# A change to a kernel

A Trainium2 kernel in raw Bass. Each change is traced through the code before it is run; then its result is given, and at the end why.

## The inputs

From the reference program:

~~~python
D_MODEL = 1024
BATCH = 1
SEQ = 1024
DEPTH = 1
MEM_LEN = 256
EXPAND = 2
D_MIX = EXPAND * D_MODEL
GLA_HEADS = 4
GLA_HEAD_K = 128
GLA_HEAD_V = 256
GLA_KEY_WIDTH = GLA_HEADS * GLA_HEAD_K
GLA_VAL_WIDTH = GLA_HEADS * GLA_HEAD_V
GLA_LOWRANK = 16
GLA_GATE_TAU = 16.0
HGRN_HEADS = 4
HGRN_HEAD_DIM = 128
HGRN_WIDTH = HGRN_HEADS * HGRN_HEAD_DIM
LB_FLOOR = 1e-30
XATTN_HEADS = 4
XATTN_HEAD_DIM = 128
XATTN_WIDTH = XATTN_HEADS * XATTN_HEAD_DIM
SPLIT_SIZES = (GLA_KEY_WIDTH, GLA_KEY_WIDTH, GLA_VAL_WIDTH, GLA_LOWRANK,
               HGRN_WIDTH, HGRN_WIDTH, HGRN_WIDTH,
               XATTN_WIDTH,
               D_MIX)
D_IN_PROJ = 6160
CHUNK = 16
NORM_EPS = 1e-6
GRID_W = 64
CTX_LEN = 256
N_MIXERS = 2
N_CONV_LAYERS = (DEPTH + N_MIXERS - 1) // N_MIXERS
N_DELTA_LAYERS = DEPTH // N_MIXERS
CONV_WIDTH = 31
DN_HEADS = 8
DN_HEAD_DIM = D_MODEL // DN_HEADS
DN_SHORT_CONV = 5
DN_CHUNK = 64
N_DIRS = 2
DN_QKV = 3 * D_MODEL
FFN_HIDDEN = 4 * D_MODEL
EPS = 1e-6
def setup_inputs(seed=0):
    out = dict(first_inputs(seed))
    for name, value in second_inputs(seed + 1).items():
        if name != "x":
            out[name + "_2"] = value
    return out
def setup_inputs(seed=0):
    import zlib
    import numpy as np
    out = dict(_drawn_inputs(seed))
    spreads = {}
    factors = {'gla_b_gate': 3.319,
     'norm1_g_2': 8.0,
     'norm2_g_2': 17.492,
     'final_g_2': 19.491,
     'conv_b_pw1_2': 8.0,
     'conv_b_dw_2': 8.0,
     'conv_ln_g_2': 23.051,
     'conv_ln_b_2': 23.63,
     'conv_b_pw2_2': 40.894}
    for name, (base, spread) in spreads.items():
        noise = np.random.default_rng([zlib.crc32(name.encode()), seed]).standard_normal(out[name].shape)
        drawn = base * np.exp(spread * noise) if base else spread * noise
        out[name] = __import__('jax').numpy.asarray(drawn.astype(out[name].dtype))
    for name, factor in factors.items():
        out[name] = (out[name] * factor).astype(out[name].dtype)
    return out
~~~

## The kernel

This version passes the check below. Parts that the changes do not touch are left out, as marked.

~~~python
from collections import Counter
from contextlib import ExitStack
import numpy as np
import concourse.bass as bass
from concourse import mybir
F32 = mybir.dt.float32
F32R = mybir.dt.float32r
U8 = mybir.dt.uint8
ALU = mybir.AluOpType
ACT = mybir.ActivationFunctionType
AXX = mybir.AxisListType.X
T = 1024
D = 1024
NT = T // 128
KT = D // 128
EPS = 1e-6
SCALE = 128.0 ** -0.5
FLOOR = 1e-30
SEG = 64
NSEG = T // SEG
TAPS = 31
PAD = TAPS // 2
SEGP = SEG + 2 * PAD
NG = 4
GT = 4
HG = 8
NH = 2 * GT
NW = 4
NM_ = 5
RATE = [0.78, 1.08, 1.5, 2.2, 0.85]
CROSS = (0.5, 0.9)
FORGET = (2.0, 3.0, 2.5)
WAIT = [4, 5, 3]
LAG = (0, 2, 4)
BY_POOL = ((0, 3, 5), (1, 5))
AHEAD_GROUPS = 4
COST = {"dve": {"glu": 0.7, "tap": 0.67, "taps_end": 0.7, "ysub": 0.7, "yadd": 0.66, "ln_r": 0.8, "z_mul": 0.7, "z_lo": 0.7, "pre": 0.75,
                "pw2": 0.75, "sq_add": 0.65, "sq_add3": 0.7, "m1_mul": 0.66, "m1_lo": 0.66, "m2_mul": 0.75, "m2_lo": 0.85, "hid_lo": 0.7,
                "w2_out": 0.75},
        "pool": {"ptap": 1.45, "split": 2.5}}
AHEAD = 2.5
POOL_LATE = 3.0
LATE, LATE_SQ, LATE_ROW = (6.0, 12.0), (1.5, 3.5), 3.0
MOD_LATE = 5.0
NMOD = 5
LAND = 3.0
TURN = 1.7
BY_DVE = 4
SKEW = (2, 4)
LATER = (2.5, 3.0, 3.0, 2.5)
PASS = 0.2133
WARM = 20
VECS = [("norm_w", 8), ("b_gate", 4), ("gla_nw", 2), ("lb", 4), ("hgrn_nw", 1), ("mem_nw", 8), ("x_nw", 1),
        ("fin_w", 8), ("c", 8), ("b_mod", 48), ("n1", 8), ("n2", 8), ("fin_g", 8), ("b_pw1", 16),
        ("w_dw", 8 * TAPS), ("b_dw", 8), ("ln_g", 8), ("ln_b", 8), ("b_pw2", 8)]
VOFF, _o = {}, 0
for _n, _c in VECS:
    VOFF[_n] = _o
    _o += _c
NV = _o
def unit_plan():
    plan = [("glr",)]
    for h in range(4):
        plan += [("gq", h), ("gk", h), ("gv", h, 0), ("gv", h, 1)]
        if h == 0:
            plan += [("mk", i) for i in range(4)] + [("mv", i) for i in range(4)]
    plan += [("hq", 0), ("hf", 0), ("hi", 0, 0), ("hi", 0, 1), ("xq", 0), ("hq", 1), ("hf", 1), ("xq", 1)]
    plan += [("hq", 2), ("hf", 2), ("hi", 1, 0), ("hi", 1, 1), ("hq", 3), ("hf", 3), ("xq", 2), ("xq", 3)]
    ahead = [("ahead", kind, f) for f in range(8) for kind in ("pa", "pg")]
    stage = [("gate", e) for e in range(6)]
    for g in range(NG):
        stage += [("wo", g, j) for j in range(4)] + [("gate", e) for e in range(4 * g + 6, min(4 * g + 10, 16))]
    for n, u in enumerate(stage):
        plan += [u] + (ahead[n // 2:n // 2 + 1] if n % 2 == 0 and n // 2 < 15 else [ahead[15]] if n == 1 else [])
    assert all(u in plan for u in ahead)
    for h in range(2):
        for f in range(8 - h):
            plan += [("pa", f, h), ("pg", f, h)]
    mlp = [[], []]
    for h in range(2):
        mlp[h] += [("w1", i, h) for i in range(GT)]
        for g in range(AHEAD_GROUPS):
            if g + 1 < AHEAD_GROUPS:
                mlp[h] += [("w1", (g + 1) * GT + i, h) for i in range(GT)]
            elif h:
                mlp[h] += [("w1", (g + 1) * GT + i, h) for i in range(GT)]
            mlp[h] += [("w2", g, j, h) for j in range(4)]
    plan += [("pw2", f, 0) for f in range(8)] + [("pa", 7, 1), ("pg", 7, 1)] + mlp[0]
    plan += [("pw2", f, 1) for f in range(8)] + [("w1", AHEAD_GROUPS * GT + i, 0) for i in range(GT)] + mlp[1]
    for g in range(AHEAD_GROUPS, HG):
        if g + 1 < HG:
            plan += [("w1", (g + 1) * GT + i, 2) for i in range(GT)]
        plan += [("w2", g, j, 2) for j in range(4)]
    return plan
UNITS = unit_plan()
BY_TOKENS = ("pa", "pg", "pw2", "w1", "w2")
def contents(unit):
    return unit[1:] if unit[0] == "ahead" else unit[:-1] if unit[0] in BY_TOKENS else unit
def is_ahead(unit):
    return unit[0] == "ahead"
def is_split(unit):
    return unit[0] in ("pa", "pg")
AHEAD_UNITS = [u[1:] for u in UNITS if is_ahead(u)]
WALL = list(dict.fromkeys(contents(u) for u in UNITS))
def is_last_square(which, f):
    return which >= 3 and f == 7
def leaves_psum(which, f):
    return which == 3 and f == 6
class Ring:
    def __init__(self, items):
        self.items, self.n = items, 0
class Plan:
    def __init__(self):
        self.order, self.nth, self.kinds = [], {}, Counter()
        self.use, self.uses, self.ended = {}, Counter(), {}
        self.square, self.before_mod, self.before_conv, self.after_conv = {}, None, {}, set()
        self.now = {"pe": 0.0, "dve": 0.0, "pool": 0.0}
    def piece(self, kind, *a):
        for eng in ("dve", "pool"):
            model = "sq_add3" if kind == "sq_add" and a[0] == 3 else kind
            if model in COST[eng]:
                self.now[eng] = max(self.now[eng], 0 if kind in ("tap", "ptap") else self.now["pe"]) + COST[eng][model]
        self.kinds[kind] += 1
        self.nth[(kind,) + a] = self.kinds[kind]
        self.order.append((kind,) + a)
    def take(self, ring, *name):
        bank = ring.items[ring.n % len(ring.items)]
        ring.n += 1
        self.uses[bank] += 1
        self.use[name] = (bank, self.uses[bank])
def make_plan():
    P = Plan()
    piece, take = P.piece, P.take
    G, S, O = Ring([0, 1, 2]), Ring([3, 4]), Ring([6, 7])
    n_units = len(UNITS)
# ... lines 136 to 140 left out
    def u_split():
# ... lines 142 to 144 left out
        if not is_split(UNITS[q]):
# ... lines 146 to 158 left out
    def u_advance(j):
        while loaded[0] < min(n_units, j + NW) and loaded[0] - NW in ended:
            u_load()
        u_splits(j)
    def u_get(*kind):
        while put:
            ended[put.pop()] = ("put_back",)
        while is_ahead(UNITS[at_unit[0]]):
# ... lines 167 to 172 left out
        assert UNITS[j] == kind, (UNITS[j], kind)
# ... lines 174 to 183 left out
    def after(us, *a):
        later(us, lambda: piece(*a))
# ... lines 186 to 224 left out
    def mixed_up_to(n):
        while len(bg) > n:
            step_in(bg)
# ... lines 228 to 248 left out
    def project(kind, out, n, before=None):
# ... lines 250 to 320 left out
    take(Ring([5]), "k_out", 0, 1)
# ... lines 322 to 329 left out
    S = Ring([3, 4, 5])
# ... lines 331 to 438 left out
    for h in range(4):
        if h:
            project(("gq", h), "q_out", h, lambda: mixed_up_to(1))
# ... lines 442 to 462 left out
    def recurrent(n):
        project(("hq", n - 4), "q_out", n, lambda: mixed_up_to(1))
        project(("hf", n - 4), "f_out", n)
        piece("forget_sig", n, 0)
        after(FORGET[0], "forget_sig", n, 1)
# ... lines 468 to 472 left out
    values(4, "hi", 0)
# ... lines 474 to 477 left out
    values(5, "hi", 1)
# ... lines 479 to 485 left out
            piece("oi_load", e)
    def gate_product(e, h):
        if h == 0:
            gate_unit[e] = u_get("gate", e)
        name = ("mix", e, h)
        take(ring[0], *name)
        gemm("proj", gate_unit[e], (name,), 8)
        if h:
            u_done(gate_unit[e], "mix", e, 1)
    def mix_out(e, h, first=True, split=True):
        if first:
            piece("mix_r", e, h)
        piece("mix", e, h)
        if split:
            mix_split(e, h)
    def mix_split(e, h):
        piece("mix_hi", e, h)
        if h and e >= 4:
            later(MOD_LATE, lambda: oi_load(e + 2))
        elif h and e < 2:
            later(MOD_LATE, lambda: oi_load(e + 4))
    def mixed(e):
        for h in range(2):
            gate_product(e, h)
            mix_out(e, h)
    mod = {"n": 0, "done": None}
    def mod_sum(least=1):
        if mod["done"] is None:
            return
        c, n = mod["done"]
        if n < least:
            mod["done"] = (c, n + 1)
            return
        mod["done"] = None
        take(S, "mod_sum", c)
        piece("mod_sum", c)
    def mods(n):
        mod_sum()
        for i in range(mod["n"], min(96, mod["n"] + n)):
            piece("mod", i)
            if i + NMOD < 96:
                after(MOD_LATE, "mod_load", i + NMOD)
            if i % 8 == 7:
                mod_sum(0)
                mod["done"] = (i // 8, 0)
        mod["n"] = min(96, mod["n"] + n)
    sq = {"n": 0, "late": [], "last": {}}
    def add_late():
        for a in sq["late"]:
            piece("sq_add", *a)
        sq["late"] = []
    def add_sq(which, f, h):
        if (which, h) not in sq["last"]:
            sq["last"][which, h] = f
            piece("sq_first", which, f, h)
            return
        i = 2 * h + sq["n"] % 2 if which == 3 else sq["n"] % 4
        sq["n"] += 1
        P.square[which, f, h] = (i, sq["last"].get(i))
        sq["last"][i] = (which, f, h)
        piece("sq", which, f, h)
        if which == 3 and f < 7:
            after(2.5, "sq_add", which, f, h)
        elif not is_last_square(which, f):
            sq["late"].append((which, f, h))
    def out_pair(what, out, g, j2, last, halves=((0, 1),), between=None):
        j = u_get(what, g, j2, *((2,) if what == "w2" else ()))
        for f in (2 * j2, 2 * j2 + 1):
            names = tuple((out, g, f, h) for h in range(2))
            for name in names:
                take(B, *name)
            gemm(what, j, names, 4, g, f)
            if f % 2:
                u_done(j, *names[1])
            for h in range(2):
                out_done(out, g, f, h, last)
    def out_done(out, g, f, h, last):
        piece(out, g, f, h)
        add_late()
        if last and not (out == "wo_out" and h and f > 1):
            for which in last:
                add_sq(which, f, h)
    def out_halves(what, out, g, last, between):
        js = [u_get(what, g, j2, *((2,) if what == "w2" else ())) for j2 in (1, 2, 3)]
        for h in range(2):
            for j, j2 in zip(js, (1, 2, 3)):
                for f in (2 * j2, 2 * j2 + 1):
                    name = (out, g, f, h)
                    take(B, *name)
                    gemm(what, j, (name,), 4, g, f)
                    out_done(out, g, f, h, last)
                if h:
                    u_done(j, out, g, 2 * j2 + 1, 1)
            if h == 0:
                between()
    def mix_pair(n):
        if n < 8:
            mix_out(n // 2, n % 2, False, False)
        if n:
            mix_split((n - 1) // 2, (n - 1) % 2)
    rate[0] = RATE[3]
    for h in range(2):
        gate_product(0, h)
    mixed_up_to(0)
    for i in range(4):
        piece("oi_load", i)
    gate_product(1, 0)
    for e, h in ((0, 0), (0, 1), (1, 0)):
        piece("mix_r", e, h)
    gate_product(1, 1)
    piece("mix_r", 1, 1)
    for e, h in ((2, 0), (2, 1), (3, 0)):
        gate_product(e, h)
        piece("mix_r", e, h)
    crossed_up_to(0)
    piece("silu_c")
    for n in range(5):
        later(TURN * n, lambda n=n: mix_pair(n))
    gate_product(3, 1)
    piece("mix_r", 3, 1)
    B = Ring([0, 1, 2, 3, 4])
    ring[0] = B
    gate_product(4, 0)
    drain()
    while sum(fin_n.values()) < sum(started.values()) or P.kinds["ot_store"] < P.kinds["turn_o"] or P.kinds["mix"] < 5:
        next_due()
    for n in range(5, 9):
        later(TURN * (n - 5), lambda n=n: mix_pair(n))
    P.before_mod = max((n for n in P.use if P.use[n][0] == 5), key=lambda n: P.use[n][1])
    for i in range(NMOD):
        piece("mod_load", i)
    for f in range(8):
        after(4.0 * f, "res_load", f)
    piece("mix_r", 4, 0)
    gate_product(4, 1)
    piece("mix_r", 4, 1)
    gate_product(5, 0)
    while P.kinds["mix_hi"] < 8:
        next_due()
    piece("mix_r", 5, 0)
    mix_out(4, 0, False)
    mods(NMOD)
    gate_product(5, 1)
    piece("mix_r", 5, 1)
    mix_out(4, 1, False)
    S = O
    def modulated(which, h):
        for k in range(8):
            piece(which + "_mul", h, k)
            if k:
                piece(which + "_lo", h, k - 1)
            piece(which + "_hi", h, k)
            if k == 7:
                piece(which + "_lo", h, k)
            yield
    def between_blocks(h):
        if h:
            for f in range(2, 8):
                for which in (1, 2):
                    add_sq(which, f, h)
                yield
# ... lines 647 to 661 left out
    for g in range(NG):
        if g < NG - 1:
            for j2 in range(4):
                out_pair("wo", "wo_out", g, j2, None)
                mods(NMOD)
# ... lines 667 to 673 left out
        for e in range(4 * g + 5, min(4 * g + 10, 16)):
# ... lines 675 to 677 left out
            elif e < 4 * g + 9:
                mixed(e)
                mods(NMOD)
            else:
                for h in range(2):
                    gate_product(e, h)
                    piece("mix_r", e, h)
                mods(NMOD)
# ... lines 686 to 688 left out
    B = Ring([(last + 1 + i) % 4 for i in range(4)])
    up_free = [True] * 10
    pace[0], window[0] = 0.2275, NW
# ... lines 692 to 710 left out
    def product(*kind):
        j = u_get(*kind)
        take(B, *kind)
        gemm("proj", j, (kind,), 8)
        u_done(j, *kind)
    def together(kinds, names):
        js = [u_get(*kind) for kind in kinds]
        for name in names:
            take(B, *name)
# ... lines 720 to 878 left out
    def hidden(i, *halves):
        j = u_get("w1", i, halves[0] if len(halves) == 1 else 2)
        names = tuple(("hid", i, h) for h in halves)
        for name in names:
            take(B, *name)
# ... lines 884 to 887 left out
    def half_group(g, h):
        for j2 in range(4):
            j = u_get("w2", g, j2, h)
            for f in (2 * j2, 2 * j2 + 1):
                name = ("w2_out", g, f, h)
                take(B, *name)
# ... lines 894 to 925 left out
    B = Ring([0, 1, 2, 3, 4, 5])
# ... lines 927 to 973 left out
    def wait_ge(self, sem, count):
        if self.seen.get(id(sem), 0) < count:
            self.eng.wait_ge(sem, count)
            self.seen[id(sem)] = count
def build_program(nc, wall, wmod, xT, memT, vecs, gup, ident_d, masks_d, out, oscr, parts):
    es = ExitStack()
    with es:
# ... lines 981 to 991 left out
        nth, use, ended = P.nth, P.use, P.ended
        sig = Signals(nc, es)
        BANKS = [es.enter_context(nc.psum_tensor(f"B{i}", [128, 512], F32))[:, :] for i in range(8)]
# ... lines 995 to 999 left out
        WH = take("WH", NW * 1024, F32R)
        wl0 = base[0]
        WL = take("WL", NW * 1024, F32R)
        RAW = at("RAW", NW * 1024, F32, wl0)
# ... lines 1004 to 1087 left out
        MX = [(at(f"MXH{i}", 1024, F32R, xo + (4 + 2 * i) * K4), at(f"MXL{i}", 1024, F32R, xo + (5 + 2 * i) * K4))
              for i in range(NM_)]
        MACC = [at(f"MACC{i}", 512, F32, xo + 14 * K4 + i * 2048) for i in range(2)]
        MRAW = at("MODRAW", NMOD * 512, F32, xo + 14 * K4 + 4096)
# ... lines 1092 to 1106 left out
        ACC[3] = at("ACC3", 512, F32, x0 + 17 * K2)
        UP = [at(f"UP{i}", UPW, F32, x0 + 18 * K2 + i * UPW * 4) for i in range(10)]
        PR = [at(f"PR{i}", 512, F32, o) for i, o in enumerate((x0 + 18 * K2 + 10 * UPW * 4, x0 + 19 * K2 + 10 * UPW * 4,
                                                              x0 + 15 * K2, hb0 + K2, hb0 + K4 + K2,
                                                              x0 + 21 * K2 + 10 * UPW * 4))]
        DGR = at("DGR", 512, F32, x0 + 20 * K2 + 10 * UPW * 4)
        SQ[3] = [at(f"SQ3{h}{i}", 512, F32, x0 + ((12, 23)[h] + i) * K2) for h in range(2) for i in range(2)]
        TN = [[at(f"TN{h}{i}", 512, F32, x0 + ((10, 25)[h] + i) * K2) for i in range(2)] for h in range(2)]
        DG3 = [at(f"DG3{h}", 512, F32, x0 + (14, 27)[h] * K2) for h in range(2)]
        HID = [[[at(f"HID{'HL'[part]}{i}{h}", 512, F32R, x0 + (h * 18 + 2 * i + part) * K2) for h in range(2)]
                for part in range(2)] for i in range(NH)]
        def acc_of(which, h):
            return BANKS[use["acc3", h][0]] if which == 3 else cut(ACC[which], h)
        def seg(b):
            return b.rearrange("p (s t) -> p s t", s=NSEG // 2)
        def up_of(f, h):
            return UP[(8 * h + f) % 10]
        def tap(f, h, k):
            return seg(up_of(f, h)[:, :])[:, :, k:k + SEG]
        def wcol(f, k):
            return vcol("w_dw", f * TAPS + k)
        FIN = [at(f"FIN{i}", 1024, F32, hb0 + i * K4) for i in range(8)]
        SQ[4] = [at(f"SQ4{i}", 512, F32, hb0 + i * 2048) for i in range(4)]
        ACC[4], DG4 = FIN[2], FIN[3]
        def slot(q):
            return slice(q % NW * 1024, q % NW * 1024 + 1024)
        raw_n, parts_n, at_slot = {}, {}, Counter()
        for q, u in enumerate(UNITS):
            kind = "parts" if is_split(u) else "raw"
            at_slot[kind, q % NW] += 1
            (parts_n if is_split(u) else raw_n)[q] = at_slot[kind, q % NW]
        back_n = {q: 1 + sum(is_ahead(UNITS[p]) for p in range(q % NW, q, NW)) for q, u in enumerate(UNITS) if is_ahead(u)}
        back_of = {u[1:]: q for q, u in enumerate(UNITS) if is_ahead(u)}
        def generation(j):
            return {"pa": 1, "pg": 1, "pw2": 2, "w1": 3}.get(UNITS[j][0], 0)
        ot_n = {}
        for p in P.order:
            if p[0] == "turn_o":
                ot_n[p[1:]] = len(ot_n)
        def mix_buf(e):
            return e if e < 4 else e % 2
        def mix_last(e):
            return e - 4 if e < 6 else e - 2
        def oi_n(e):
            return 1 if e < 4 else e // 2
        def wait_mix_hi(w, e, h):
            w.wait_ge(sig["mix_hi"], nth["mix_hi", e, h])
        def wait_mix_lo(w, e, h):
            if e < BY_DVE:
                w.wait_ge(sig["mix_lo_dve"], nth["mix_hi", e, h])
            else:
                w.wait_ge(sig["mix_lo"], nth["mix_hi", e, h] - 2 * BY_DVE)
        def e_tiles(e):
            n, f = (e // 2, e % 2) if e < 8 else (e - 4, 0)
            return [(n, hh, f) for hh in range(2)]
        fin_n = {p[1:]: i for i, p in enumerate(p for p in P.order if p[0] == "rms")}
        def wait_full(w, *name):
            b, i = use[name]
            w.wait_ge(full[b], i)
        def wait_taken(w, *name):
            b, i = use[name]
            w.wait_ge(taken[b], i)
        def wait_unit_read(w, q):
            name = ended[q]
            if is_ahead(UNITS[q]):
                w.wait_ge(sig[f"d_back{q % NW}"], 32 * back_n[q])
            elif name[0] == "mv_end" and name[1] < 3:
                w.wait_ge(sig["mv_unit"], name[1] + 1)
            else:
                wait_full(w, *(("mv_out", 1) if name[0] == "mv_end" else name))
        def wait_x_done(w):
            w.wait_ge(sig["x_lo"], 8)
            w.wait_ge(sig["x_add"], 7)
        def pe_program(pe):
            w = Waits(pe)
            def start(name, first=True):
                b, i = use[name]
                if first and i > 1:
                    w.wait_ge(taken[b], i - 1)
                if name in P.after_conv:
                    w.wait_ge(sig["taps_end"], P.kinds["taps_end"])
                return BANKS[b], full[b]
            def weights(j):
                if is_split(UNITS[j]):
                    w.wait_ge(sig[f"d_hi{j % NW}"], 16 * parts_n[j])
                else:
                    w.wait_ge(sig[f"w_hi{j % NW}"], raw_n[j])
                return WH[:, slot(j)], WL[:, slot(j)]
            def wait_low(j):
                if is_split(UNITS[j]):
                    w.wait_ge(sig[f"d_lo{j % NW}"], 16 * parts_n[j])
                else:
                    w.wait_ge(sig[f"w_lo{j % NW}"], raw_n[j])
# ... lines 1200 to 1208 left out
            def proj(j, k, nk, names, passes=(0, 1, 2)):
                hi, lo = weights(j)
                ks = slice(k * 128, k * 128 + 128)
                gen = generation(j)
                for n in passes:
                    a, part = ((hi, 0), (hi, 1), (lo, 0))[n]
# ... lines 1215 to 1244 left out
            def mk(h, k, j):
                bank, done = start(("mk_out", h), k == 0)
                hi, lo = weights(j)
                w.wait_ge(sig["m_lo"], k + 1)
                for n, (a, part) in enumerate(((hi, 0), (hi, 1), (lo, 0))):
# ... lines 1250 to 1255 left out
            def mv(k, m, j):
                bank, done = start(("mv_out", m), k == 0)
                hi, lo = weights(j)
                w.wait_ge(sig["m_lo"], k + 1)
                for n, (part, b) in enumerate(((0, hi), (1, hi), (0, lo))):
# ... lines 1261 to 1268 left out
            def values(v, hf, tl, k, j):
                bank, done = start(("v_out", v, hf), tl == 0 and k == 0)
                hi, lo = weights(j)
                t = 2 * hf + tl
                for n, (part, b) in enumerate(((0, hi), (1, hi), (0, lo))):
# ... lines 1274 to 1367 left out
            def pairs(j, k, f, names, rhs, wait_rhs):
                hi, lo = weights(j)
                ks = slice(k * 256 + f % 2 * 128, k * 256 + f % 2 * 128 + 128)
                for n, (a, part) in enumerate(((hi, 0), (hi, 1), (lo, 0))):
# ... lines 1372 to 1465 left out
        def wait_out_product(w):
            wait_full(w, "wo_out", 3, 7, 1)
            w.wait_ge(sig["mix_m"], nth["mix", 15, 1])
# ... lines 1469 to 1522 left out
        def square_ready(w, which, f, h):
            if which < 3:
                wait_taken(w, "wo_out", 3, f, h)
                w.wait_ge(sig["mix_m"], nth["mix", 15, 1])
# ... lines 1527 to 1536 left out
        def act_program(ac):
# ... lines 1538 to 1543 left out
            def split(q):
                w.wait_ge(sig[f"d_raw{q % NW}"], 16 * raw_n[q])
                if q >= NW:
                    wait_unit_read(w, q - NW)
                copy(WH[:, slot(q)], RAW[:, slot(q)]).then_inc(sig[f"w_hi{q % NW}"], 1)
# ... lines 1549 to 1668 left out
            def mod_load(i):
                if i < NMOD:
                    wait_mixers_done(w)
                else:
                    w.wait_ge(sig["mod"], i - NMOD + 1)
                ac.dma_start(MRAW[:, i % NMOD * 512:i % NMOD * 512 + 512], wmod[i, :, :]).then_inc(sig[f"d_mod{i % NMOD}"], 16)
            def mix(e, h):
                ga = GA[mix_buf(e)]
                wait_taken(w, "mix", e, h)
                ac.activation(cut(ga, h), cut(ga, h), ACT.Silu).then_inc(sig["mix_silu"], 1)
            def mix_hi(e, h):
                ga, m = GA[mix_buf(e)], e % NM_
                w.wait_ge(sig["mix_m"], nth["mix", e, h])
# ... lines 1682 to 1706 left out
            def m1_hi(h, k):
# ... lines 1708 to 1711 left out
                wait_full(w, "mix", 15, 1)
# ... lines 1713 to 1724 left out
            def glu(f, h):
# ... lines 1726 to 1728 left out
                if n < 2:
                    w.wait_ge(sig["mix_m"], nth["mix", 15, 1])
# ... lines 1731 to 1749 left out
            def ptap(f, h, k):
                n = pool_taps.index((f, h, k))
# ... lines 1752 to 1807 left out
            work = dict(x_hi_lo=x_hi_lo, split=split, x_square=x_square, x_row=x_row, m_square=m_square, m_tile=m_tile,
                        mk_out=mk_out, mv_out=mv_out, gate_up=gate_up, gate_log=gate_log, gate_exp=gate_exp, v_out=v_out,
                        bounds=bounds, forget_sig=forget_sig, turn_k=turn_k, chunk=chunk, turn_o=turn_o, x_score=x_score,
                        x_turn=x_turn, x_value=x_value, silu_c=silu_c, mod_load=mod_load, mix=mix, mix_hi=mix_hi, sq_first=sq_first, sq=sq, m1_hi=m1_hi,
                        m2_hi=m2_hi, glu=glu, pre=pre, ptap0=ptap0, ptap=ptap, ysq_first=ysq_first, ysq=ysq, z_hi=z_hi, hid=hid)
            ac.dma_start(RAW[:, slot(0)], wall[WALL.index(contents(UNITS[0])), :, :]).then_inc(sig["d_raw0"], 16)
# ... lines 1814 to 1819 left out
        def dve_program(dv):
# ... lines 1821 to 1831 left out
            def x_hi_lo(k):
                w.wait_ge(sig["x_hi"], k + 1)
                w.wait_ge(sig[f"d_x{k}"], 16)
                stt(hb(1, k), xr[k], vcol("norm_w", k), hb(0, k).bitcast(F32), ALU.mult, ALU.subtract).then_inc(sig["x_lo"], 1)
# ... lines 1836 to 1846 left out
            def x_sum():
                mean_plus_eps(xr_r, ("x_sum",), slice(0, 8), D)
# ... lines 1849 to 1858 left out
            def m_sum():
                mean_plus_eps(mr, ("m_sum",), slice(0, 2), D)
# ... lines 1861 to 1863 left out
            def m_tile(k):
# ... lines 1865 to 1868 left out
                ks = slice(k * 256, (k + 1) * 256)
# ... lines 1870 to 1873 left out
                tt(mhl[1][:, ks], tm, mhl[0][:, ks].bitcast(F32), ALU.subtract).then_inc(sig["m_lo"], 1)
# ... lines 1875 to 1900 left out
            def gate_sub(h, hf):
# ... lines 1902 to 1905 left out
                tt(g, BANKS[b], g, ALU.subtract).then_inc(taken[b], 1)
            def bounds():
                lb_ = vcols("lb", 4)
                tt(ex, lb_, lb_, ALU.subtract).then_inc(sig["lb0"], 1)
# ... lines 1910 to 1914 left out
                tt(ex, pr, pr, ALU.subtract).then_inc(sig["lb"], 1)
# ... lines 1916 to 1959 left out
                    w.wait_ge(sig["mask"], 7)
                    mv = masks[:, l * 256:(l + 1) * 256].rearrange("p (n h) -> p n h", h=H)
                    r = 128 - H if l > 3 else 128
                    dv.copy_predicated(av[0:r], mv[0:r], bv[0:r]).then_inc(taken[b], 1)
            def chunk(n, c):
                width = 256 if n < 4 else 128
                if c == 7:
                    return
                b, i = use["kv", n, c]
                new = ST[:, c % 3 * 256:c % 3 * 256 + width]
                wait_full(w, "kv", n, c)
                if c == 0:
                    dv.tensor_copy(new, BANKS[b][:, 0:width]).then_inc(taken[b], 1)
                else:
                    old = ST[:, (c - 1) % 3 * 256:(c - 1) % 3 * 256 + width]
                    wait_taken(w, "kv", n, c - 1)
                    w.wait_ge(sig["level_t"], nth["level", n, 6, c // 4])
                    stt(new, old, decay(n, 7, c // 4)[:, c % 4:c % 4 + 1], BANKS[b][:, 0:width], ALU.mult,
                        ALU.add).then_inc(taken[b], 1)
            def rms(n, hh):
                w.wait_ge(sig["o_sq"], osq_n[n, 4 * hh + 3])
                ss, rs = sums_of(n)
                ts(hs(rs, hh), hs(ss, hh), 1.0 / (256 if n < 4 else 128), EPS, ALU.mult, ALU.add).then_inc(sig["rms"], 1)
            def scale(n, hh):
                w.wait_ge(sig["rms_pow"], nth["rms", n, hh])
                for c in range(4 * hh, 4 * hh + 4):
                    i = ts(osb(n, c), osb(n, c), sums_of(n)[1][:, c:c + 1], None, ALU.mult)
                i.then_inc(sig["scale"], 1)
            def x_score(n, t):
                b, i = use["x_score", n, t]
                wait_full(w, "x_score", n, t)
                if n > 8:
                    wait_taken(w, "x_score", n - 1, t)
                dv.tensor_reduce(NM[:, t:t + 1], BANKS[b][:, 0:256], AXX, ALU.min).then_inc(sig["x_min"], 1)
                wait_taken(w, "x_score", n, t)
                dv.reciprocal(SE[:, t:t + 1], SE[:, t:t + 1]).then_inc(sig["x_rcp"], 1)
            def mix_r(e, h):
                b, i = use["mix", e, h]
                ga = cut(GA[mix_buf(e)], h)
                wait_full(w, "mix", e, h)
                wait_full(w, "o", 7, 7)
                if e >= 4:
                    wait_mix_lo(w, mix_last(e), 1)
                tt(ga, BANKS[b], cut(R, h), ALU.mult).then_inc(taken[b], 1)
            def mix(e, h):
                ga = cut(GA[mix_buf(e)], h)
                w.wait_ge(sig["mix_silu"], nth["mix", e, h])
                w.wait_ge(sig[f"d_oi{mix_buf(e)}"], 16 * oi_n(e))
                tt(ga, ga, cut(OI[mix_buf(e)], h), ALU.mult).then_inc(sig["mix_m"], 1)
            def mix_hi(e, h):
                if e >= BY_DVE:
                    return
                hi, lo = MX[e % NM_]
                wait_mix_hi(w, e, h)
                tt(cut(lo, h), cut(GA[mix_buf(e)], h), cut(hi, h).bitcast(F32), ALU.subtract).then_inc(sig["mix_lo_dve"], 1)
            def mod(i):
                c, k = i // 8, i % 8
                acc, src = BANKS[5], MRAW[:, i % NMOD * 512:i % NMOD * 512 + 512]
                w.wait_ge(sig[f"d_mod{i % NMOD}"], 16 * (i // NMOD + 1))
                if i:
                    w.wait_ge(sig["mod"], i)
                if k == 0:
                    w.wait_ge(sig["silu_c"], 1)
                    if c == 0:
                        wait_taken(w, *P.before_mod)
                    ts(acc, src, sc[:, 0:1], None, ALU.mult).then_inc(sig["mod"], 1)
                elif k < 7:
                    stt(acc, src, sc[:, k:k + 1], acc, ALU.mult, ALU.add).then_inc(sig["mod"], 1)
                else:
                    if c < 2:
                        wait_mixers_done(w)
                    else:
                        wait_full(w, "mod_sum", c - 2)
                    stt(MACC[c % 2][:, :], src, sc[:, 7:8], acc, ALU.mult, ALU.add).then_inc(sig["mod"], 1)
            def mod_sum(c):
                b, i = use["mod_sum", c]
                cs = slice(c * 4, c * 4 + 4)
                wait_full(w, "mod_sum", c)
                tt(modcol[:, cs], BANKS[b][:, 0:4], vcols("b_mod", 48)[:, cs], ALU.add).then_inc(taken[b], 1)
            def wo_out(g, f, h):
                b, i = use["wo_out", g, f, h]
# ... lines 2041 to 2046 left out
            def sq_add(which, f, h):
# ... lines 2048 to 2050 left out
                n = added[which, h].index((which, f, h))
# ... lines 2052 to 2066 left out
            def n1_sum(h):
                mean_plus_eps(hs(R1, h), ("n1_sum", h), slice(4 * h, 4 * h + 4), D)
# ... lines 2069 to 2095 left out
            def m1_lo(h, k):
                w.wait_ge(sig["m1_hi"], nth["m1_hi", h, k])
                stt(hb(1, k, h), TM[(8 * h + k) % 4][:, :], modcol[:, k:k + 1], hb(0, k, h).bitcast(F32), ALU.add,
                    ALU.subtract).then_inc(sig["m1_lo"], 1)
# ... lines 2100 to 2106 left out
            def m2_lo(h, k):
                w.wait_ge(sig["m2_hi"], nth["m2_hi", h, k])
                stt(hb(1, k, h), TN[h][k % 2][:, :], modcol[:, 24 + k:25 + k], hb(0, k, h).bitcast(F32), ALU.add,
                    ALU.subtract).then_inc(sig["m2_lo"], 1)
# ... lines 2111 to 2204 left out
            def z_lo(h, f):
                w.wait_ge(sig["z_hi"], nth["z_hi", h, f])
                wait_product(w, h)
                tt(hb(1, f, h), CO[h][f][:, :], hb(0, f, h).bitcast(F32), ALU.subtract).then_inc(sig["z_lo"], 1)
# ... lines 2209 to 2222 left out
            def n3_sum(h):
                mean_plus_eps(hs(R3, h), ("n3_sum", h), slice(4 * h, 4 * h + 4), D)
# ... lines 2225 to 2228 left out
            def hid_lo(i, h):
# ... lines 2230 to 2234 left out
                tt(HID[i % NH][1][h][:, :], BANKS[b], HID[i % NH][0][h][:, :].bitcast(F32), ALU.subtract).then_inc(taken[b], 1)
# ... lines 2236 to 2239 left out
                if g:
                    wait_taken(w, "w2_out", g - 1, f, h)
                else:
                    wait_taken(w, "pw2", f, h)
                stt(rh(f, h), BANKS[b], modcol[:, 40 + f:41 + f], rh(f, h), ALU.mult, ALU.add).then_inc(taken[b], 1)
            def n4_sum(h):
                mean_plus_eps(hs(R4, h), ("n4_sum", h), slice(4 * h, 4 * h + 4), D)
            def n4_row(h):
                w.wait_ge(sig["n4_pow"], h + 1)
                wait_full(w, "hid", 4 * HG - 1, 1)
                tt(*spread_of(cut(DG4, h), hs(R4, h), 4), ALU.mult).then_inc(sig["n4_row"], 1)
            def final(h, k):
                b, i = use["n4_row", h]
                wait_full(w, "n4_row", h)
                wait_taken(w, "w2_out", HG - 1, k, h)
                stt(rh(k, h), rh(k, h), vcol("fin_g", k), BANKS[b], ALU.mult,
                    ALU.mult).then_inc(taken[b] if k == 7 else sig["final"], 1)
            work = dict(x_hi_lo=x_hi_lo, x_square=x_square, mask=mask, x_sum=x_sum, x_diag=x_diag, m_square=m_square,
                        m_sum=m_sum, m_diag=m_diag, m_tile=m_tile, glr=glr, q_out=q_out, k_out=k_out, f_out=f_out,
                        gate_up=gate_up, gate_sub=gate_sub, bounds=bounds, forget=forget, diag=diag, level=level,
                        chunk=chunk, rms=rms, scale=scale, x_score=x_score, mix_r=mix_r, mix=mix, mix_hi=mix_hi, mod=mod, mod_sum=mod_sum,
                        wo_out=wo_out, sq_add=sq_add, w1_col=w1_col, n1_sum=n1_sum, n1_diag=n1_diag, m1_mul=m1_mul,
                        m1_lo=m1_lo, m2_mul=m2_mul, m2_lo=m2_lo, glu=glu, tap=tap_, taps_end=taps_end,
                        r1_dg=r1_dg, pre=pre, ysub=ysub, yadd=yadd, ln_r=ln_r, z_mul=z_mul, z_lo=z_lo, gbv=gbv, a2=a2, pw2=pw2, n3_sum=n3_sum, n3_row=n3_row, hid_lo=hid_lo,
                        w2_out=w2_out, n4_sum=n4_sum, n4_row=n4_row, final=final)
            w.wait_ge(sig["d_nw"], 16)
            for kind, *a in P.order:
                if kind in work:
                    work[kind](*a)
        def pool_program(po):
            w = Waits(po)
            def root(o, made):
                n = o.shape[1]
                po.tensor_tensor(o, o, mhalf[:, 0:n], ALU.pow).then_inc(sig[made], 1)
            def split(q):
                raw, hi, lo = RAW[:, slot(q)], WH[:, slot(q)], WL[:, slot(q)]
                w.wait_ge(sig[f"d_raw{q % NW}"], 16 * raw_n[q])
                if q >= NW:
                    wait_unit_read(w, q - NW)
                w.wait_ge(sig[f"w_hi{q % NW}"], raw_n[q])
                po.tensor_tensor(lo, raw, hi.bitcast(F32), ALU.subtract).then_inc(sig[f"w_lo{q % NW}"], 1)
            def x_sum():
                wait_taken(w, "x_sum")
                root(xr_r, "x_pow")
            def m_sum():
                wait_taken(w, "m_sum")
                root(mr, "m_pow")
            def rms(n, hh):
                w.wait_ge(sig["rms"], nth["rms", n, hh])
                root(hs(sums_of(n)[1], hh), "rms_pow")
            def mix_hi(e, h):
                if e < BY_DVE:
                    return
                hi, lo = MX[e % NM_]
                wait_mix_hi(w, e, h)
                po.tensor_tensor(cut(lo, h), cut(GA[mix_buf(e)], h), cut(hi, h).bitcast(F32), ALU.subtract).then_inc(sig["mix_lo"], 1)
            def n1_sum(h):
                wait_taken(w, "n1_sum", h)
                root(hs(R1, h), "n1_pow")
                w.wait_ge(sig["n1_b"], h + 1)
                root(hs(R2, h), "n1_pow")
            def pads(late):
                wait_out_product(w)
                if late:
                    wait_full(w, "n1_row", 1)
                for up in (UP[8:] if late else UP[:8]):
                    po.memset(seg(up[:, :])[:, :, 0:PAD], 0.0)
                    i = po.memset(seg(up[:, :])[:, :, PAD + SEG:SEGP], 0.0)
                i.then_inc(sig["pads"], 1)
            def ptap(f, h, k):
                n = pool_taps.index((f, h, k))
                w.wait_ge(sig["ptap_act"], n + 1)
                if k > 1:
                    w.wait_ge(sig["ptap"], n)
                else:
                    w.wait_ge(sig["ptap0"], nth["ptap0", f, h])
                co = CO[h][f][:, :]
                po.tensor_tensor(co, co, product_of[n][0][:, :], ALU.add).then_inc(sig["ptap"], 1)
            def ln_r(h):
                wait_taken(w, "ysum", h)
                root(hs(RV, h), "ln_pow")
# ... lines 2321 to 2325 left out
            def n4_sum(h):
                wait_taken(w, "n4_sum", h)
                root(hs(R4, h), "n4_pow")
            work = dict(split=split, x_sum=x_sum, m_sum=m_sum, rms=rms, mix_hi=mix_hi,
                        n1_sum=n1_sum, pads=pads, ptap=ptap, ln_r=ln_r, n3_sum=n3_sum, n4_sum=n4_sum)
            po.memset(ones[:, :], 1.0).then_inc(sig["ones"], 1)
            po.memset(mhalf, -0.5).then_inc(sig["mhalf"], 1)
            w.wait_ge(sig["mhalf"], 1)
            for kind, *a in P.order:
                if kind in work:
                    work[kind](*a)
        def sp_program(sp):
            w = Waits(sp)
            def load_x(k):
                sp.dma_start(xr[k], xT[:, k, :]).then_inc(sig[f"d_x{k}"], 16)
            def load(q):
                if q >= NW:
                    wait_unit_read(w, q - NW)
                if is_split(UNITS[q]):
                    of = contents(UNITS[q])
                    back = back_of[of]
                    w.wait_ge(sig[f"d_back{back % NW}"], 32 * back_n[back])
                    n = AHEAD_UNITS.index(of)
                    sp.dma_start(WH[:, slot(q)].bitcast(F32), parts[n, 0, :, :]).then_inc(sig[f"d_hi{q % NW}"], 16)
                    sp.dma_start(WL[:, slot(q)].bitcast(F32), parts[n, 1, :, :]).then_inc(sig[f"d_lo{q % NW}"], 16)
                else:
                    sp.dma_start(RAW[:, slot(q)], wall[WALL.index(contents(UNITS[q])), :, :]).then_inc(sig[f"d_raw{q % NW}"], 16)
            def put_back(q):
                n = AHEAD_UNITS.index(contents(UNITS[q]))
                w.wait_ge(sig[f"w_hi{q % NW}"], raw_n[q])
                sp.dma_start(parts[n, 0, :, :], WH[:, slot(q)].bitcast(F32)).then_inc(sig[f"d_back{q % NW}"], 16)
                w.wait_ge(sig[f"w_lo{q % NW}"], raw_n[q])
                sp.dma_start(parts[n, 1, :, :], WL[:, slot(q)].bitcast(F32)).then_inc(sig[f"d_back{q % NW}"], 16)
            def ot_store(n, hh, f):
                m = ot_n[n, hh, f]
                e = 2 * n + f if n < 4 else 4 + n
                wait_taken(w, "turn_o", n, hh, f)
                sp.dma_start(oscr[e, :, hh * 512:(hh + 1) * 512], OT[m % 4][:, :]).then_inc(sig[f"d_ot{m % 4}"], 16)
            def oi_load(e):
                for t in e_tiles(e):
                    w.wait_ge(sig[f"d_ot{ot_n[t] % 4}"], 16 * (ot_n[t] // 4 + 1))
                wait_full(w, "o", 7, 7)
                if e >= 4:
                    w.wait_ge(sig["mix_m"], nth["mix", mix_last(e), 1])
                sp.dma_start(OI[mix_buf(e)][:, :], oscr[e, :, :]).then_inc(sig[f"d_oi{mix_buf(e)}"], 16)
            def res_load(f):
                wait_mixers_done(w)
                if f >= 6:
                    wait_mix_lo(w, f - 4, 1)
                elif f >= 4:
                    w.wait_ge(sig["mix_m"], nth["mix", f - 2, 1])
                load_x(f)
            def final(h, k):
                if k == 7:
                    wait_taken(w, "n4_row", h)
                else:
                    w.wait_ge(sig["final"], 7 * h + k + 1)
                sp.dma_start(out[k * 128:(k + 1) * 128, h * 512:(h + 1) * 512], rh(k, h)).then_inc(sig["d_out"], 16)
            work = dict(load=load, put_back=put_back, ot_store=ot_store, oi_load=oi_load, res_load=res_load, final=final)
            load_x(0)
            sp.dma_start(vec[:, 0:8], vecs[:, 0:8]).then_inc(sig["d_nw"], 16)
            load_x(1)
            load(1)
            for k in range(2, 8):
                load_x(k)
            sp.dma_start(vec[:, 8:NV], vecs[:, 8:NV]).then_inc(sig["d_vec"], 16)
            sp.dma_start(ident[:, :], ident_d).then_inc(sig["d_ident"], 16)
            load(2)
            sp.dma_start(mraw[:, :], memT).then_inc(sig["d_mem"], 16)
            sp.dma_start(mst[:, :], masks_d).then_inc(sig["d_mask"], 16)
            sp.dma_start(gupt[0:16, :], gup).then_inc(sig["d_gup"], 16)
            load(3)
            for kind, *a in P.order:
                if kind in work:
                    work[kind](*a)
            w.wait_ge(sig["d_out"], 16 * 16)
        block = es.enter_context(nc.Block())
        @block.tensor
        def _(eng):
            pe_program(eng)
        @block.scalar
        def _(eng):
            act_program(eng)
        @block.vector
        def _(eng):
            dve_program(eng)
        @block.gpsimd
        def _(eng):
            pool_program(eng)
        @block.sync
        def _(eng):
            sp_program(eng)
def lay_out(inputs):
# ... lines 2419 to 2424 left out
    for n, c in (("gq", 512), ("gk", 512), ("gv", 1024), ("glr", 16), ("hq", 512), ("hf", 512), ("hi", 512),
                 ("xq", 512), ("gate", 2048)):
# ... lines 2427 to 2431 left out
    for i, u in enumerate(WALL):
# ... lines 2433 to 2440 left out
        elif n in ("gv", "hi"):
# ... lines 2442 to 2492 left out
~~~

## The check

Each version is built for the chip and then run in the instruction-level simulator with its race detector on. The run must end, and the outputs must be finite and agree with the reference within bounds. A version can fail by a data race, a semaphore race, a deadlock, NaN or inf, wrong values, a read of memory that it has not written, or a refusal by the build. The simulator fills memory that was never written with NaN and refuses most reads of bytes that still belong to an earlier tile. The race detector takes semaphore waits and drains, with what follows from them, as order. Queue order serves between TensorE's matmuls and transposes, except in the row-tile case below; on another engine it does not order a compute instruction's write after an earlier compute instruction's read, whatever the distance. It also counts as data races, when nothing orders them, two engines on one PSUM bank and 32-partition quadrant, reads included; two matmuls from different row tiles of one tiling mode into one bank and quadrant; and two Pool instructions in which different Q7 cores both read or both write the same 16 partitions, the cores being counted from each operand's start partition. A wait on an engine's compute instruction covers its earlier compute instructions. Most reads of SBUF or PSUM bytes last written under another tensor's name are refused, padding included.

## Change 1, to the kernel above

~~~diff
--- before.py
+++ after.py
@@ -43,6 +43,7 @@
 LATE, LATE_SQ, LATE_ROW = (6.0, 12.0), (1.5, 3.5), 3.0
 MOD_LATE = 5.0
 NMOD = 5
+MOD_STEP = 1.2
 LAND = 3.0
 TURN = 1.7
 BY_DVE = 4
@@ -524,7 +525,7 @@
         for i in range(mod["n"], min(96, mod["n"] + n)):
             piece("mod", i)
             if i + NMOD < 96:
-                after(MOD_LATE, "mod_load", i + NMOD)
+                after(MOD_LATE + MOD_STEP * (i % NMOD), "mod_load", i + NMOD)
             if i % 8 == 7:
                 mod_sum(0)
                 mod["done"] = (i // 8, 0)
@@ -584,16 +585,13 @@
         if n:
             mix_split((n - 1) // 2, (n - 1) % 2)
     rate[0] = RATE[3]
-    for h in range(2):
-        gate_product(0, h)
-    mixed_up_to(0)
+    for e, h in ((0, 0), (0, 1), (1, 0), (1, 1)):
+        gate_product(e, h)
+        piece("mix_r", e, h)
+        if (e, h) == (0, 1):
+            mixed_up_to(0)
     for i in range(4):
         piece("oi_load", i)
-    gate_product(1, 0)
-    for e, h in ((0, 0), (0, 1), (1, 0)):
-        piece("mix_r", e, h)
-    gate_product(1, 1)
-    piece("mix_r", 1, 1)
     for e, h in ((2, 0), (2, 1), (3, 0)):
         gate_product(e, h)
         piece("mix_r", e, h)
@@ -603,7 +601,7 @@
         later(TURN * n, lambda n=n: mix_pair(n))
     gate_product(3, 1)
     piece("mix_r", 3, 1)
-    B = Ring([0, 1, 2, 3, 4])
+    B = Ring([1, 2, 3, 4, 0])
     ring[0] = B
     gate_product(4, 0)
     drain()
@@ -1144,11 +1142,11 @@
             if p[0] == "turn_o":
                 ot_n[p[1:]] = len(ot_n)
         def mix_buf(e):
-            return e if e < 4 else e % 2
+            return (e + 2) % 4 if e < 4 else e % 2
         def mix_last(e):
-            return e - 4 if e < 6 else e - 2
+            return e - 2
         def oi_n(e):
-            return 1 if e < 4 else e // 2
+            return max(1, e // 2)
         def wait_mix_hi(w, e, h):
             w.wait_ge(sig["mix_hi"], nth["mix_hi", e, h])
         def wait_mix_lo(w, e, h):
@@ -1997,7 +1995,8 @@
                 b, i = use["mix", e, h]
                 ga = cut(GA[mix_buf(e)], h)
                 wait_full(w, "mix", e, h)
-                wait_full(w, "o", 7, 7)
+                if mix_buf(e) < 2:
+                    wait_full(w, "o", 7, 7)
                 if e >= 4:
                     wait_mix_lo(w, mix_last(e), 1)
                 tt(ga, BANKS[b], cut(R, h), ALU.mult).then_inc(taken[b], 1)
@@ -2364,16 +2363,17 @@
             def oi_load(e):
                 for t in e_tiles(e):
                     w.wait_ge(sig[f"d_ot{ot_n[t] % 4}"], 16 * (ot_n[t] // 4 + 1))
-                wait_full(w, "o", 7, 7)
+                if mix_buf(e) < 2:
+                    wait_full(w, "o", 7, 7)
                 if e >= 4:
                     w.wait_ge(sig["mix_m"], nth["mix", mix_last(e), 1])
                 sp.dma_start(OI[mix_buf(e)][:, :], oscr[e, :, :]).then_inc(sig[f"d_oi{mix_buf(e)}"], 16)
             def res_load(f):
                 wait_mixers_done(w)
                 if f >= 6:
-                    wait_mix_lo(w, f - 4, 1)
+                    wait_mix_lo(w, f - 6, 1)
                 elif f >= 4:
-                    w.wait_ge(sig["mix_m"], nth["mix", f - 2, 1])
+                    w.wait_ge(sig["mix_m"], nth["mix", f - 4, 1])
                 load_x(f)
             def final(h, k):
                 if k == 7:
~~~

### Trace

1. Hunks in the diff's order.
 - `MOD_STEP = 1.2` is a new constant.
 - `mods`: the delay of `mod_load` i+5 becomes 5.0 + 1.2*(i%5), touching MRAW slots and `d_mod0..4`.
 - Plan: `mix_r` for e=0,1 now follows each gate product, and `mixed_up_to(0)` comes after (0,1). The four `oi_load` pieces follow all four products.
 - The ring B now starts at bank 1.
 - `mix_buf`: e=0,1,2,3 maps to 2,3,0,1. `mix_last` is e-2. `oi_n` is max(1, e//2).
 - `mix_r` and `oi_load` wait for "o" 7 7 only for buffers 0 and 1.
 - `res_load` waits on e=0,1 in place of e=2,3.

2. `MOD_STEP`. Delays for i=0..4 are 5.0, 6.2, 7.4, 8.6, 9.8, and i=5 goes back to 5.0. Does that break a slot? Load 9 goes to slot 4 and load 10 to slot 0. Load 10 waits `mod` >= 6 and load 9 waits `mod` >= 5. Each slot has its own semaphore, and DVE waits 16*(i//5+1): mod(9) waits 32 on `d_mod4`, mod(10) waits 48 on `d_mod0`. Loads of one slot stay guarded by the `mod` count. No slot is overwritten early by this.

3. `oi_n`. Buffer 0 is loaded for e=2,4,6,...,14: counts 1,2,3,...,7, and e//2 gives the same. Buffer 1 takes e=3,5,...,15: 1,2,...,7, equal to e//2. Buffers 2 and 3 are loaded once, for e=0 and e=1: max(1,0)=1. The thresholds 16*oi_n match the loads.

4. `res_load`. The old waits tie x tiles 4,5 to the OI use of e=2,3, and tiles 6,7 to the GA use of e=2,3, which sat in buffers 2 and 3. Those buffers now hold e=0 and e=1. f=4,5 waits `mix` 0,1 through f-4; f=6,7 waits `mix_lo` 0,1 through f-6. The mapping is followed. The addresses are in omitted lines.

5. The dropped "o" 7 7 wait. Do buffers 2 and 3 overlay something the last "o" product or the mixers still read? The declarations of GA and OI are left out, so this stays open. `oi_load` still waits `d_ot` for its own tiles.

6. The early `mix_r` pieces. mix_r(0,0) waits `full` of its own bank through `wait_full(w, "mix", e, h)`, and its product was put in the plan just before. It writes GA[2]. No earlier mix user of that buffer exists, so no further mix wait is due. The ring change alters bank numbers in `use`; `start` still waits `taken[b] >= i-1`, whichever bank comes up.

7. `mix_last`. Predecessors in each buffer: e=4 reuses buffer 0 after e=2; e=5 reuses buffer 1 after e=3; e=6 after e=4. So e-2 names the right predecessor. The question is whether that predecessor has been finished at the place in the plan where `mix_r` of e=4 stands.

8. Order around `mix_r(4,0)`. The first batch is `for n in range(5): later(TURN * n, ...)`. mix_pair(n) emits mix_out(n//2, n%2) without its split, then mix_split of n-1. Pairs 0..4 thus emit `mix` for (0,0),(0,1),(1,0),(1,1),(2,0), and `mix_hi` for (0,0),(0,1),(1,0),(1,1). After the loop that requires `P.kinds["mix"]` >= 5, the counts are mix=5 and mix_hi=4.
 The next lines are `for n in range(5, 9): later(TURN * (n - 5), ...)`, the five `mod_load` pieces, the `after(..., "res_load", f)` calls, and then `piece("mix_r", 4, 0)`. mix_hi(2,1) comes from pair 6, due at 1.7. Between its scheduling and `piece("mix_r", 4, 0)` there is no `gemm`, `drain` or `next_due`. `piece` itself only advances counters and appends to `order`. Hence in `P.order` mix_r(4,0) stands before mix_hi(2,0), before mix(2,1), and before mix_hi(2,1).
 Could `later` run its function at once? It is omitted, but the later line `while P.kinds["mix_hi"] < 8: next_due()` exists to pull pending pairs out, and the loop on `P.kinds["mix"] < 5` does likewise. These show deferral.

9. The wait itself. On DVE, `mix_r(4,0)` runs `if e >= 4: wait_mix_lo(w, mix_last(e), 1)`. With mix_last(4)=2, and 2 < BY_DVE=4, this becomes `w.wait_ge(sig["mix_lo_dve"], nth["mix_hi", 2, 1])`. The `mix_hi` order is (0,0)=1,(0,1)=2,(1,0)=3,(1,1)=4,(2,0)=5,(2,1)=6, so the threshold is 6.
 `mix_lo_dve` is incremented only in DVE's own `mix_hi`, `...then_inc(sig["mix_lo_dve"], 1)`. DVE walks `for kind, *a in P.order`, and by then has issued four. The value is 4, and increments 5 and 6 are behind the waiting instruction in the same stream. The Trainium skill's architecture overview gives each engine its own instruction stream and program counter, so no other engine can issue them. `Waits.seen` does not skip the wait either: no earlier piece on DVE waits `mix_lo_dve` for 6, since on DVE only `mix_r` with e>=4 uses it.

10. Before the change mix_last(4) was 0, threshold 2, already met by mix_split(0,1) in pair 2. The new wait names the true predecessor, since GA[0] still holds e=2, but the piece order was not moved to suit.

11. `mix_r(5,0)`: mix_last is 3, threshold 8, and the plan loops until 8 `mix_hi` pieces stand before it. This one would be met. For e=6, `wait_mix_lo(4,1)` is on Pool's `mix_lo`; the rest of that order is partly omitted.

12. `oi_load(4)` is still scheduled 5.0 after mix_split(0,1), yet waits `mix_m` of (2,1), which belongs to pair 5. SP may stand there in front of weight loads. mix(2,1) on DVE is itself behind the stuck mix_r(4,0), so SP stops as well; this is a consequence and adds to the same hang.

13. Weighing: the DVE wait for its own later increment is certain on every schedule. The open overlay of buffers 2 and 3 (step 5) is only possible. The forecast is that the run stops with DVE at mix_r(4,0), waiting for `mix_lo_dve` >= 6 at value 4, and the other engines then wait behind it.

Verdict before the run: it deadlocks (chance of passing: 4 in 100).

### Result

The version deadlocked.

~~~text
DeadlockException: Deadlock detected!
simulate(): machine quiescent with 9 timeline(s) still parked — deadlock:
  Core 0: DVE waits for an instruction of its own.
  Core 0: DVE is stuck at I-15735 (TensorTensor, kernel.py:1821): mix_lo_dve (Sem139) is 4 and must be >= 6. DVE I-15739 (TensorTensor, kernel.py:1821) would add 1, but comes 2 instructions after this wait, on the same engine; 3 more instructions would add to it.
  Core 0: SP is stuck at I-19813 (DMACopy, kernel.py:2370): mix_m (Sem203) is 5 and must be >= 6. DVE I-15737 (TensorTensor, kernel.py:1821) would add 1, but comes 1 instruction after I-15735, where DVE is stuck; 26 more instructions would add to it.
  Core 0: PL is stuck at I-18454 (TensorTensor, kernel.py:2279): w_hi3 (Sem129) is 12 and must be >= 13. ACT I-12338 (Activation, kernel.py:1538) would add 1, but comes 12 instructions after I-12319, where ACT is stuck; 38 more instructions would add to it.
  Core 0: PE is stuck at I-4681 (EventSemaphore, just before kernel.py:1376): w_hi3 (Sem129) is 12 and must be >= 13. ACT I-12338 (Activation, kernel.py:1538) would add 1, but comes 12 instructions after I-12319, where ACT is stuck; 38 more instructions would add to it.
  Core 0: ACT is stuck at I-12319 (DMACopy, kernel.py:1672): d_ot3 (Sem193) is 112 and must be >= 128. SP I-19815 (DMACopy, kernel.py:2362) would add 16, but co
~~~

## Trying a fix

Step 9 found it: `mix_r(4,0)` on DVE wants `mix_lo_dve` >= 6 at 4. Step 12's SP wait, `mix_m` 5 of 6, also closes its own cycle: ACT's `mod_load` needs `d_ot3` from SP behind `oi_load(4)`. Both pieces must follow e=2's work. The ACT line is cut.

~~~diff
--- before.py
+++ after.py
@@ -502,8 +502,6 @@
     def mix_split(e, h):
         piece("mix_hi", e, h)
-        if h and e >= 4:
+        if h and e >= 2:
             later(MOD_LATE, lambda: oi_load(e + 2))
-        elif h and e < 2:
-            later(MOD_LATE, lambda: oi_load(e + 4))
     def mixed(e):
         for h in range(2):
@@ -615,9 +613,11 @@
     for f in range(8):
         after(4.0 * f, "res_load", f)
+    gate_product(4, 1)
+    while P.kinds["mix_hi"] < 6:
+        next_due()
     piece("mix_r", 4, 0)
-    gate_product(4, 1)
     piece("mix_r", 4, 1)
     gate_product(5, 0)
-    while P.kinds["mix_hi"] < 8:
+    while P.kinds["mix_hi"] < 8 or P.kinds["oi_load"] < 5:
         next_due()
     piece("mix_r", 5, 0)
~~~

Six `mix_hi` pieces now stand before `mix_r(4,0)`, and `oi_load(4)` follows `mix_split(2,1)` but precedes `mix(4,0)`, so each wait points to earlier pieces. The three products (4,0), (4,1), (5,0) use banks 1, 2, 3, so the later `mix_r` blocks none. Risks: the load of e=5 likely comes in time, and the left-out overlay of buffers 2 and 3 may hide a race. The waits that `res_load` moved point the same way as the buffers. Chance of passing: 77 in 100.

The patched version deadlocked.

~~~text
DeadlockException: Deadlock detected!
simulate(): machine quiescent with 7 timeline(s) still parked — deadlock:
  Core 0: ACT waits for DVE, DVE waits for ACT.
  Core 0: ACT is stuck at I-12411 (EventSemaphore, just before kernel.py:1538): mix_m (Sem203) is 10 and must be >= 11. DVE I-15889 (TensorTensor, kernel.py:1821) would add 1, but comes 3 instructions after I-15885, where DVE is stuck; 21 more instructions would add to it.
  Core 0: DVE is stuck at I-15885 (EventSemaphore, just before kernel.py:1825): d_mod4 (Sem208) is 64 and must be >= 80. ACT I-12418 (DMACopy, kernel.py:1672) would add 16, but comes 4 instructions after I-12411, where ACT is stuck; 14 more instructions would add to it.
[cut]
~~~

### A second try, on top of the first

The first fault is gone; one that it hid shows. DVE waits `d_mod4` >= 80. With `16 * (i // NMOD + 1)` and slot 4 that is `mod(24)`. ACT waits `mix_m` >= 11, the eleventh `mix`, (5,0), in `mix_hi(5,0)`. DVE has `mix(5,0)` behind `mod(24)`, ACT has the awaited DMA behind `mix_hi(5,0)`: a cycle. So `mod_load` 24 stands after `mod` 24 in the plan. `MOD_STEP` set it off: i=19 delays that load 9.8, not 5.0, and nothing makes it precede its reader. The rest of the message is cut. A repair can place each load before the piece that reads it. Pulling due pieces in `mods` does so and keeps the stagger. `mix` relies on `oi_load` by time alone too, so `mix_out` gets the same guard.

~~~diff
--- before.py
+++ after.py
@@ -497,4 +497,6 @@
         if first:
             piece("mix_r", e, h)
+        while ("oi_load", e) not in P.nth:
+            next_due()
         piece("mix", e, h)
         if split:
@@ -522,4 +524,6 @@
         mod_sum()
         for i in range(mod["n"], min(96, mod["n"] + n)):
+            while ("mod_load", i) not in P.nth:
+                next_due()
             piece("mod", i)
             if i + NMOD < 96:
~~~

`P.nth` holds every placed piece; load i, past the first five, is scheduled by `mod` i-5, and `oi_load(e)`, from e=4 on, by `mix_split(e-2, 1)`, so the loops end and both loads stand before their readers. The load's own wait, `mod` >= i-4, points backward, so this cycle cannot return. New risks: `next_due` also pulls other pending pieces early, and its body is left out. The overlay of buffers 2 and 3 is still unseen, though the run has now passed their use without a report. Chance of passing: 77 in 100.

The patched version passed the check.

The passing run confirms that the order of the plan was the fault; the patched version was not run on a chip. The patch cures it and keeps the buffer rotation and `MOD_STEP`. Loads may be pulled ahead of their stagger. The first forecast's "each wait points to earlier pieces" holds for the pieces it names and not for every wait: `mod(24)` stood before its load. "by time alone" is false for e=0 to 4: the first four loads are placed outright before the `mix` pairs, and `P.kinds["oi_load"] < 5` already guarded e=4. No run tested the `mix_out` guard alone.

## Why change 1 failed

The rule comes from the code and the messages: an in-order stream cannot pass a wait for its own later increment. The Trainium skill's overview gives each engine its own instruction stream and program counter, so a chip would hang too (not run). Before the change `mix_last(4)` was 0 and its threshold 2, met by increments already placed. With the shifted buffers `mix_r(4,0)` needs half 0 of e=2 finished, count 5 (threshold 6 takes in half 1 as well), and only four increments stood before it, so lowering the threshold far enough to pass would have been unsound; the pieces had to move.

The second run showed a fault of the same family across two engines. Where a DMA's piece stands after its reader in the plan, the issuing engine may have to pass a wait for work that the reader's engine does only later, and then neither moves. A DMA's piece placed before its reader rules this out, as long as every other wait points backward too. The `after` delay gives a due time and no such order. With the flat `MOD_LATE` the version above the change passed, so the stagger likely moved the load past its reader. The first try also moved pieces, and no run separates the two.

The trace in hindsight. Steps 8 and 9 decided it: threshold 6, four increments issued, the next ones behind the wait.

Step 12 is false in "this is a consequence". By the code SP, DVE and ACT form a cycle without `mix_r(4, 0)`: `oi_load(4)` needs `mix(2, 1)`, whose Silu likely follows a `mod_load` on ACT that needs an `ot_store` behind `oi_load(4)`. The first try moved both pieces at once, so no run showed that cycle alone.

Step 2 asked whether a late load breaks a slot, and not whether each load still stands in the plan before the `mod` that reads it. The second run stopped there.

Step 8 inferred from omitted `later` that the pairs are deferred; the counts 4 and 5 settle that. Step 5's doubt about buffers 2 and 3 is settled for the check: the patched version still leaves those waits out and passed with the race detector on. The declarations remain unprinted.

To carry over. When a buffer rotation changes which earlier user a wait names, recount the new threshold against the increments already placed before that wait in the same engine's order, and follow every other engine's wait that uses the same index function. When a delay changes, check that each load is still placed before the piece that waits for it, or that nothing ahead of the load on its issuing engine waits for work behind that piece.
